# A change to a kernel

A Trainium2 kernel in Tile. Each change is traced through the code before it is run; then its result is given, and at the end why.

## The inputs

From the reference program:

~~~python
D_MODEL = 1024
BATCH = 1
SEQ = 2048
DEPTH = 1
DEC_BATCH = 8
DEC_SEQ = 8
PAST_LEN = 16384
PAGE_SIZE = 128
N_HEADS = 16
N_KV_HEADS = 4
HEAD_DIM = 64
KV_GROUP = N_HEADS // N_KV_HEADS
ATTN_WIDTH = N_HEADS * HEAD_DIM
KV_WIDTH = N_KV_HEADS * HEAD_DIM
WINDOW = 128
W_BUF = min(WINDOW, PAST_LEN)
ROPE_DIM = HEAD_DIM // 4
ROPE_THETA = 500000.0
SSD_WIDTH = 2 * D_MODEL
SSD_HEAD_DIM = 64
SSD_HEADS = SSD_WIDTH // SSD_HEAD_DIM
SSD_GROUPS = 4
SSD_HPG = SSD_HEADS // SSD_GROUPS
D_STATE = 128
CONV_WIDTH = 4
CONV_DIM = SSD_WIDTH + 2 * SSD_GROUPS * D_STATE
SSD_CHUNK = 128
N_BRANCH = 2
EPS = 1e-6
OFF_Q = ATTN_WIDTH
OFF_K = OFF_Q + KV_WIDTH
OFF_V = OFF_K + KV_WIDTH
OFF_ZA = OFF_V + ATTN_WIDTH
OFF_ZS = OFF_ZA + SSD_WIDTH
OFF_XBC = OFF_ZS + CONV_DIM
OFF_DT = OFF_XBC + SSD_HEADS
IN_DIM = OFF_DT + N_BRANCH * D_MODEL
kernel_name = "hybrid_swa_sink_ssd_gated_step"
_first_inputs = setup_inputs
_narrow_inputs = setup_inputs
~~~

The reference program's inputs, by name, type and shape:

~~~text
x_prompt: float32 [1, 2048, 1024]
x_sample: float32 [8, 8, 1024]
cache_k: float32 [1, 8, 128, 4, 64]
cache_v: float32 [1, 8, 128, 4, 64]
state_conv: float32 [1, 8, 3, 3072]
state_ssm: float32 [1, 8, 32, 64, 128]
norm_w: float32 [1, 1024]
w_in: float32 [1, 1024, 9760]
q_norm_w: float32 [1, 64]
k_norm_w: float32 [1, 64]
sinks: float32 [1, 16]
conv_w: float32 [1, 4, 3072]
conv_b: float32 [1, 3072]
dt_bias: float32 [1, 32]
A_log: float32 [1, 32]
D_skip: float32 [1, 32]
ssd_norm_w: float32 [1, 2048]
w_attn_proj: float32 [1, 1024, 1024]
w_ssd_proj: float32 [1, 2048, 1024]
w_out: float32 [1, 1024, 1024]
~~~

## The kernel

This version passes the check below. Parts that the changes do not touch are left out, as marked.

~~~python
from contextlib import ExitStack
import numpy as np
import concourse.bacc as bacc
import concourse.bass as bass
import concourse.tile as tile
from concourse import bass_utils, mybir
F32 = mybir.dt.float32
F32R = mybir.dt.float32r
AF = mybir.ActivationFunctionType
ALU = mybir.AluOpType
AX = mybir.AxisListType
PSUM = bass.MemoryType.PSUM
DRAM = bass.MemoryType.DRAM
P = 128
D = 1024
KT = D // P
TB = 512
TS = TB + 64
NT = TB // P
NH, NKV, HD, HG = 16, 4, 64, 4
EPS = 1e-6
PAST = 16384
ROPE = 16
OFF_K, OFF_V, OFF_ZA, OFF_ZS = 1024, 1280, 1536, 2560
OFF_X = 4608
OFF_B = OFF_X + 2048
OFF_C = OFF_B + 512
OFF_DT = 7680
OFF_GA = OFF_DT + 32
OFF_GS = OFF_GA + D
CONV_DIM = 3072
NEG = -3.0e38
SPLIT3 = ((0, 0), (0, 1), (1, 0))
C_ID, C_TRI, C_MASK = 0, 128, 256
C_TRIS, C_BLK, C_OH, C_MSK_S = 512, 640, 768, 776
C_END = 912
C_HALF = C_END
# ... lines 38 to 54 left out
    key = np.arange(136) - P
# ... lines 56 to 59 left out
    def rope(pos):
        ang = (pos.astype(np.float32)[:, None] * inv[None, :]).astype(np.float32).astype(np.float64)
        cs, sn = np.cos(ang), np.sin(ang)
        return np.concatenate([cs, cs, np.ones((len(pos), HD - ROPE)), -sn, sn], 1).astype(np.float32)
# ... lines 64 to 66 left out
def build(tc, nc, a, o, seq, phases=("T1", "S", "T2"), dbg=None):
    NB = seq // TB
    V, A, G, PE, SY = nc.vector, nc.scalar, nc.gpsimd, nc.tensor, nc.sync
    top = ExitStack()
    w_in = a["w_in"][0]
    dram = top.enter_context(tc.tile_pool(name="dram", bufs=1, space=DRAM))
    const = top.enter_context(tc.tile_pool(name="const", bufs=1))
    def dt_(name, shape, dtype=F32):
        return dram.tile(shape, dtype, name=name, tag=name)
    def ct_(name, shape, dtype=F32):
        return const.tile(shape, dtype, name=name, tag=name)
# ... lines 78 to 93 left out
    def dump(name, t):
        if dbg is not None and name in dbg:
            SY.dma_start(dbg[name], t)
# ... lines 97 to 122 left out
    wrow = ct_("wrow", [P, 2, 80])
    hs = ct_("hs", [P, KT, 64])
    dts = ct_("dts", [P, 32])
    wraw_p = top.enter_context(tc.tile_pool(name="wraw", bufs=2))
    cur = {}
    def split(hi, lo, src, **kw):
        A.copy(hi, src)
        V.tensor_tensor(lo, src, hi.bitcast(F32), ALU.subtract)
    def wtile(parts, width=256):
        raw = wraw_p.tile([P, KT, 256], F32, name="raw", tag="raw")
        for c, src in parts:
            n = src.shape[1]
            SY.dma_start(raw[:, :, c : c + n], src.rearrange("(k p) c -> p k c", p=P))
        hl = cur["whl"].tile([P, 2, KT, cur["w"]], F32R, name="whl", tag="whl")
        return raw, hl
    def wload(parts):
        raw, hl = wtile(parts)
        split(hl[:, 0, :, :256], hl[:, 1, :, :256], raw)
        return raw, hl
    def proj_cm(ps, hl, c0, hT, first=True, last=True):
        n = len(hT) * 3
        i = 0
        for k, ht in enumerate(hT):
            for x, y in SPLIT3:
                PE.matmul(
                    ps, hl[:, x, k, c0 : c0 + P], ht[:, y, :],
                    start=first and i == 0, stop=last and i == n - 1,
                )
                i += 1
    def proj_w(pool, hl, c0, hT, smp):
        halves = ((0, TS // 2), (TS // 2, TS // 2)) if smp else ((0, TB),)
        out = [(pool.tile([P, TB], F32, name="mm", tag="mm")[:, :n], lo, n) for lo, n in halves]
        i = 0
        for k, ht in enumerate(hT):
            for x, y in SPLIT3:
                for ps, lo, n in out:
                    PE.matmul(
                        ps, hl[:, x, k, c0 : c0 + P], ht[:, y, lo : lo + n],
                        start=i == 0, stop=i == 3 * len(hT) - 1,
                    )
                i += 1
        return out
    def proj_tm(ps, hl, n, hT, tt, m=P):
        i = 0
        for k, ht in enumerate(hT):
            for x, y in SPLIT3:
                PE.matmul(
                    ps, ht[:, x, tt * P : tt * P + m], hl[:, y, k, :n],
                    start=i == 0, stop=i == 3 * len(hT) - 1,
                )
                i += 1
    def proj_s(ps, raw, hT, k0=0, views=None, first=True, last=True):
        n = raw.shape[1]
        for k in range(n):
            for half in range(2):
                rhs = raw[:, k, half * P : half * P + P] if views is None else views(k, half)
                PE.matmul(
                    ps[64 * half : 64 * half + 64], hT[:, k0 + k, :], rhs,
                    start=first and k == 0, stop=last and k == n - 1,
                )
    def rpow(dst, src, scale, eps, tmp):
        G.tensor_scalar(tmp, src, scale, eps, ALU.mult, ALU.add)
        G.tensor_tensor(dst, tmp, mhalf[: dst.shape[0], : dst.shape[1]], ALU.pow)
    def init2():
        SY.dma_start(cst[:, C_MASK:], a["consts"][:, C_MASK:C_END])
        SY.dma_start(sink, a["sinks"][0].partition_broadcast(P))
        V.tensor_scalar(nsink, sink, -1.0, None, ALU.mult)
        for i, nm in enumerate(("q_norm_w", "k_norm_w")):
            w = a[nm][0]
            SY.dma_start(wrow[:, i, :64], w.partition_broadcast(P))
            SY.dma_start(wrow[:, i, 64:72], w[8:16].partition_broadcast(P))
            SY.dma_start(wrow[:, i, 72:80], w[0:8].partition_broadcast(P))
        V.tensor_scalar(wrow[:, 0], wrow[:, 0], 0.125, None, ALU.mult)
    def late(dst, src):
        tc.keep_in_program_order(SY.dma_start(dst, src))
    def init3(xp, trp):
        rows = xp.tile([P, 2, P], F32, name="rows3", tag="xt")
# ... lines 200 to 202 left out
        ips = trp.tile([P, 256], F32, name="tr", tag="tr")
# ... lines 204 to 215 left out
        for hl in range(2):
            late(Dcol[64 * hl : 64 * hl + 64], dv[hl].partition_broadcast(64))
    def norm_x(xt, jp, nwb, n=P):
        st = jp.tile([P, 3], F32, name="rs", tag="rs", bufs=2)[:n]
        junk = jp.tile([P, D], mybir.dt.bfloat16, name="junk", tag="junk")
        A.activation(junk[:n], xt, AF.Square, accum_out=st[:, 0:1])
        rpow(st[:, 2:3], st[:, 0:1], 1.0 / D, EPS, st[:, 1:2])
        if nwb is None:
            V.tensor_scalar(xt, xt, st[:, 2:3], None, ALU.mult)
        else:
            V.scalar_tensor_tensor(out=xt, in0=xt, scalar=st[:, 2:3], in1=nwb[:n], op0=ALU.mult, op1=ALU.mult)
    def prep_first(xp, jp, zap, trp):
        rows = jp.tile([KT, P], F32, name="rows", tag="rows")
        zz = zap.tile([P, HG, TB], F32, name="zs", tag="zs").rearrange("p (i c) t -> p i (c t)", i=2)
        xts = [xp.tile([P, D], F32, name="xt", tag="xt") if tt < 2 else zz[:, tt - 2] for tt in range(NT)]
# ... lines 231 to 233 left out
        ips = trp.tile([P, KT], F32, name="tr", tag="tr")
        PE.transpose(ips, rows, ident[:KT, :KT])
        nw = jp.tile([P, KT], F32, name="nw", tag="nw")
# ... lines 237 to 240 left out
        for k in range(KT):
            tp = trp.tile([P, TB], F32, name="tr", tag="tr")
            for tt in range(NT):
                PE.transpose(tp[:, tt * P : (tt + 1) * P], xts[tt][:, k * P : (k + 1) * P], ident)
            ht = cur["h"].tile([P, 2, TB], F32R, name="hT", tag="hT")
# ... lines 246 to 253 left out
    def prep_h(b, xp, jp, trp, nwb):
        for tt in range(NT):
            ts = slice(tt * P, (tt + 1) * P)
            xt = xp.tile([P, D], F32, name="xt", tag="xt")
            SY.dma_start(xt, a["x_prompt"][0, b * TB + tt * P : b * TB + (tt + 1) * P, :])
            norm_x(xt, jp, nwb)
            for kh in range(2):
                tp = trp.tile([P, 4, P], F32, name="tr", tag="tr")
# ... lines 262 to 264 left out
                st = xp.tile([P, 2, 4, P], F32R, name="hst", tag="hst", bufs=2)
# ... lines 266 to 268 left out
    def prep_s(xp, jp, trp, nwb):
        xsm = xp.tile([64, D], F32, name="xsm", tag="xt")
        SY.dma_start(xsm, a["x_sample"].rearrange("b t d -> (b t) d"))
        norm_x(xsm, jp, nwb, 64)
        tp = trp.tile([P, KT, 64], F32, name="tr", tag="tr")
        for k in range(KT):
            PE.transpose(tp[:, k], xsm[:, k * P : (k + 1) * P], ident[:64, :64])
        V.tensor_copy(hs, tp)
    def load_h(b, smp):
        hT = []
        for k in range(KT):
            ht = cur["h"].tile([P, 2, cur["hw"]], F32R, name="hT", tag="hT")
            SY.dma_start(ht[:, :, :TB].bitcast(F32), h_d[b][k // 4][:, k % 4])
            if smp:
                split(ht[:, 0, TB:], ht[:, 1, TB:], hs[:, k])
            hT.append(ht)
        return hT
    def za_parts(pair, hgp):
        c = OFF_ZA + pair * 512 + hgp * P
        return [(kvl * P, w_in[:, c + kvl * 256 : c + kvl * 256 + P]) for kvl in range(2)]
    def norm_rope(wk, ps, rows, n, tab, qi, nt):
        w = n * HD
        sq = wk.tile([P, TB], F32, name="sq", tag="sq", bufs=1)
        A.activation(sq[:rows, :w], ps, AF.Square)
        r = wk.tile([P, 16], F32, name="r", tag="r")
        r2 = wk.tile([P, 16], F32, name="r2", tag="r2")
        V.tensor_reduce(r[:rows, :n], sq[:rows, :w].rearrange("p (a b) -> p a b", b=HD), AX.X, ALU.add)
        rpow(r[:rows, :n], r[:rows, :n], 1.0 / HD, EPS, r2[:rows, :n])
        qn = wk.tile([P, 8, HD], F32, name="qn", tag="qn", bufs=1)
# ... lines 298 to 301 left out
        qr = wk.tile([P, 8, HD], F32, name="qr", tag="qr")
# ... lines 303 to 305 left out
        def tb(x0, x1):
            return tab[:, :, qi, x0:x1].unsqueeze(2).to_broadcast([rows, nt, h, x1 - x0])
        G.tensor_tensor(r4, q4, tb(0, 64), ALU.mult)
        t16 = wk.tile([P, 8, ROPE], F32, name="t16", tag="t16")
# ... lines 310 to 314 left out
    def masked_max(s, mx, i, sc, msk, rows):
        V.tensor_tensor_reduce(
            out=s[:rows, i, : sc.shape[1]], in0=sc, in1=msk, scale=1.0, scalar=NEG,
            op0=ALU.add, op1=ALU.max, accum_out=mx[:rows, i : i + 1],
        )
    def softmax(wk, s, mx, width, nsk, sk, n):
        ng = wk.tile([P, 4], F32, name="ng", tag="ng")
        V.scalar_tensor_tensor(out=ng[:, :n], in0=mx[:, :n], scalar=-1.0, in1=nsk, op0=ALU.mult, op1=ALU.min)
        es_ = wk.tile([P, 4], F32, name="es", tag="es")
        V.tensor_tensor(es_[:, :n], sk, ng[:, :n], ALU.add)
        A.activation(es_[:, :n], es_[:, :n], AF.Exp)
        den = wk.tile([P, 4], F32, name="den", tag="den")
# ... lines 327 to 334 left out
    def phase_t1():
        with ExitStack() as es:
            def pool(name, bufs, **kw):
                return es.enter_context(tc.tile_pool(name=name, bufs=bufs, reuse_waits="tile", **kw))
# ... lines 339 to 353 left out
            raw_dt = one.tile([P, KT, 32], F32, name="raw_dt")
            sb = min(2, NB - 1)
            KTT = kvp.tile([P, 2, NKV, 5 * P], F32R, name="KTT")
            vT = kvp.tile([P, 5, 256], F32, name="vT")
            def sample_cols(raw, dst):
                pss = mmp.tile([P, P], F32, name="mm", tag="mm")
                proj_s(pss, raw, hs)
                zt = wk.tile([P, P], F32, name="zt", tag="zt", bufs=1)
                V.tensor_copy(zt, pss)
                for d, src in dst(zt):
                    SY.dma_start(d, src)
            def za_tile(b, pair, hgp, hT, zs):
                raw, hl = wtile(za_parts(pair, hgp))
                r5 = raw.rearrange("p k (v h d) -> p k v h d", v=2, h=2)
                for hgl in range(2):
                    ov = [hl[:, i, :, hgl * P : hgl * P + P].rearrange("p k (v d) -> p k v d", v=2) for i in range(2)]
                    split(ov[0], ov[1], r5[:, :, :, hgl, :])
                for hgl in range(2):
                    ps = mmp.tile([P, TB], F32, name="mm", tag="mm")
                    proj_cm(ps, hl, hgl * P, hT)
                    th = wk.tile([P, TB], F32, name="th", tag="th", bufs=1)
                    A.activation(th, ps, AF.Tanh, scale=0.5)
                    V.scalar_tensor_tensor(
                        out=zs[:, 2 * hgp + hgl], in0=th, scalar=1.0, in1=ps, op0=ALU.add, op1=ALU.mult
                    )
                if b == sb:
                    pss = mmp.tile([P, P], F32, name="mm", tag="mm")
                    proj_s(pss, raw, hs, views=lambda k, half: r5[:, k, :, half, :])
                    zt = wk.tile([P, P], F32, name="zt", tag="zt", bufs=1)
                    V.tensor_copy(zt, pss)
                    tp = trp.tile([P, P], F32, name="tr", tag="tr")
                    PE.transpose(tp, zt, ident)
                    A.activation(zt, tp, AF.Tanh, scale=0.5)
                    V.scalar_tensor_tensor(out=zt, in0=zt, scalar=1.0, in1=tp, op0=ALU.add, op1=ALU.mult)
                    ct = pair * 4 + hgp * 2
                    SY.dma_start(zss_d[:, ct : ct + 2].rearrange("p c t -> p (c t)"), zt)
            def k_tile(b, hT, tab):
                raw, hl = wload([(0, w_in[:, OFF_K : OFF_K + 256])])
                if b > 0:
                    G.tensor_copy(KTT[:, :, :, 0:P], KTT[:, :, :, 4 * P :].bitcast(F32))
                for tp2 in range(2):
                    ps = mmp.tile([P, TB], F32, name="mm", tag="mm")
                    for j in range(2):
                        proj_tm(ps[:, j * 256 : (j + 1) * 256], hl, 256, hT, 2 * tp2 + j)
                    kr = norm_rope(wk, ps, P, 8, tab[:, 2 * tp2 : 2 * tp2 + 2], 1, 2)
                    if b == NB - 1 and tp2 == 1:
                        SY.dma_start(o["k_win_p"], kr[:, 4:].rearrange("p h d -> p (h d)"))
                    for j in range(2):
                        tt = 2 * tp2 + j
                        kd = wk.tile([P, NKV, 2, HD], F32, name="kd", tag="kd", bufs=1)
                        G.tensor_copy(kd, kr[:, 4 * j : 4 * j + 4].unsqueeze(2).to_broadcast([P, NKV, 2, HD]))
                        tr = trp.tile([P, NKV, P], F32, name="tr", tag="tr")
                        for kv in range(NKV):
                            PE.transpose(tr[:, kv], kd[:, kv].rearrange("p a d -> p (a d)"), ident)
                        ks = slice((tt + 1) * P, (tt + 2) * P)
                        A.copy(KTT[:, 0, :, ks], tr)
                        V.tensor_tensor(KTT[:, 1, :, ks], tr, KTT[:, 0, :, ks].bitcast(F32), ALU.subtract)
                if b == sb:
                    sample_cols(raw, lambda t: [(qks_d[:, 512:640], t)])
            def v_tile(b, hT):
                if b == 0:
                    SY.dma_start(raw_dt, w_in[:, OFF_DT : OFF_DT + 32].rearrange("(k p) c -> p k c", p=P))
                raw, hl = wload([(0, w_in[:, OFF_V : OFF_V + 256])])
                split(hl[:, 0, :, 256:288], hl[:, 1, :, 256:288], raw_dt)
                if b > 0:
                    G.tensor_copy(vT[:, 0], vT[:, 4])
                dtt = wk.tile([P, NT, 32], F32, name="dtt", tag="dtt", bufs=1)
                for tt in range(NT):
                    ps = mmp.tile([P, 288], F32, name="mm", tag="mm")
                    proj_tm(ps, hl, 288, hT, tt)
                    A.copy(vT[:, tt + 1], ps[:, :256])
                    V.tensor_copy(dtt[:, tt], ps[:, 256:288])
                SY.dma_start(dt_d[b], dtt)
                if b == NB - 1:
                    SY.dma_start(o["v_win_p"], vT[:, 4])
                if b == sb:
                    sample_cols(raw, lambda t: [(vn_d[:, P * f : P * f + P], t[64 * f : 64 * f + 64]) for f in range(2)])
                    psd = mmp.tile([P, 32], F32, name="mm", tag="mm")
                    for k in range(KT):
                        for f in range(2):
                            PE.matmul(psd[64 * f : 64 * f + 64], hs[:, k], raw_dt[:, k], start=k == 0, stop=k == KT - 1)
                    V.tensor_copy(dts, psd)
            def q_tile(b, kv, hT, tab):
                raw, hl = wload([(0, w_in[:, kv * 256 : kv * 256 + 256])])
                out = []
                for tp2 in range(2):
                    ps = mmp.tile([P, TB], F32, name="mm", tag="mm")
                    for j in range(2):
                        proj_tm(ps[:, j * 256 : (j + 1) * 256], hl, 256, hT, 2 * tp2 + j)
                    qr = norm_rope(wk, ps, P, 8, tab[:, 2 * tp2 : 2 * tp2 + 2], 0, 2)
                    tr = trp.tile([P, 2, 2, P], F32, name="tr", tag="tr")
                    for j in range(2):
                        for h in range(2):
                            src = qr[:, 4 * j + 2 * h : 4 * j + 2 * h + 2].rearrange("p a d -> p (a d)")
                            PE.transpose(tr[:, j, h], src, ident)
                    qT = qtp.tile([P, 2, HG, P], F32R, name="qT", tag="qT")
                    qv = qT.rearrange("p j (h a) t -> p a j h t", a=2)
                    for a in range(2):
                        ra, rb = slice(64 * a, 64 * a + 64), slice(64 - 64 * a, 128 - 64 * a)
                        A.copy(qv[ra, a], tr[ra])
                        V.tensor_tensor(qv[rb, a], tr[ra], qv[ra, a].bitcast(F32), ALU.subtract)
                    out += [qT[:, j] for j in range(2)]
                if b == sb:
                    sample_cols(raw, lambda t: [(qks_d[:, P * kv : P * kv + P], t)])
                return out
            def attn_unit(b, pair, tt, qTs, zs):
# ... lines 460 to 463 left out
                po = trp.tile([P, HG, P], F32, name="tr", tag="tr")
                for kvl in range(2):
                    kv = 2 * pair + kvl
                    s = sp.tile([P, HG, P], F32, name="s", tag="s")
                    mx = smp.tile([P, HG], F32, name="mx", tag="mx")
                    for hh in range(2):
                        sc = scp.tile([P, 2, 256], F32, name="sc", tag="sc")
# ... lines 471 to 486 left out
                    PT = ptp.tile([P, 2, HG, P], F32, name="PT", tag="PT")
                    tr = trp.tile([P, HG, P], F32, name="tr", tag="tr")
# ... lines 489 to 498 left out
                for w in ws:
                    for kvl in range(2):
# ... lines 501 to 505 left out
                        if w == ws[0] and kvl == 0:
                            tc.add_manual_dep(
# ... lines 508 to 514 left out
            nwb = one.tile([P, D], F32, name="nwb")
            halves = one.tile([P, 2, P], F32, name="halves")
            def tables(b):
# ... lines 518 to 521 left out
                tab0 = wk.tile([P, NT, 80], F32, name="tab0", tag="tab0", bufs=1)
                SY.dma_start(tab0, a["rope_p"][b * TB : (b + 1) * TB].rearrange("(t p) c -> p t c", p=P))
                tab = wk.tile([P, NT, 2, 80], F32, name="tab", tag="tab", bufs=1)
# ... lines 525 to 530 left out
            for b in range(NB):
# ... lines 532 to 534 left out
                for pair in range(2):
                    zs = zap.tile([P, HG, TB], F32, name="zs", tag="zs")
# ... lines 537 to 554 left out
    def phase_sa(oas):
        with ExitStack() as es:
            def pool(name, bufs, **kw):
                return es.enter_context(tc.tile_pool(name=name, bufs=bufs, reuse_waits="tile", **kw))
# ... lines 559 to 563 left out
            qks = one.tile([P, 10, HD], F32, name="qks")
            SY.dma_start(qks.rearrange("p h d -> p (h d)"), qks_d)
            zss = one.tile([P, 8, 64], F32, name="zss")
            SY.dma_start(zss, zss_d)
            tab0 = one.tile([P, 80], F32, name="tab0s")
            SY.dma_start(tab0, a["rope_s"])
            tabs = one.tile([P, 1, 2, 80], F32, name="tabs")
            V.tensor_tensor(tabs[:, 0], tab0.unsqueeze(1).to_broadcast([P, 2, 80]), wrow, ALU.mult)
            q = norm_rope(wk, qks[:, :8].rearrange("p h d -> p (h d)"), P, 8, tabs, 0, 1)
            QS = one.tile([64, NKV, 8, HG, 8], F32, name="QS")
            for jj in range(2):
                tr = trp.tile([64, 4, P], F32, name="tr", tag="tr")
# ... lines 576 to 589 left out
            KN = one.tile([64, NKV, 64], F32, name="KN")
            tr = trp.tile([64, 2, P], F32, name="tr", tag="tr")
# ... lines 592 to 597 left out
            po = op.tile([P, 2, 8, 32], F32, name="po", tag="po")
            for b in range(8):
                ck = wk.tile([P, 256], F32, name="ck", tag="ck")
                cv = wk.tile([P, 256], F32, name="cv", tag="cv")
                SY.dma_start(ck, a["cache_k"][0, b].rearrange("j h d -> j (h d)"))
                vn = wk.tile([8, 256], F32, name="vn", tag="vn")
                SY.dma_start(vn, vn_d[8 * b : 8 * b + 8])
                SY.dma_start(cv, a["cache_v"][0, b].rearrange("j h d -> j (h d)"))
                tr = trp.tile([64, NKV, P], F32, name="tr", tag="tr")
                for kv in range(NKV):
                    PE.transpose(tr[:, kv], ck[:, kv * HD : (kv + 1) * HD], ident)
                KC = wk.tile([64, NKV, P], F32, name="KC", tag="KC", bufs=1)
                A.copy(KC, tr)
                sc = scp.tile([P, 136], F32, name="sc", tag="sc")
# ... lines 612 to 618 left out
                s = wk.tile([P, 1, 136], F32, name="ss", tag="ss")
                mx = wk.tile([P, 4], F32, name="mx", tag="mx")
                masked_max(s, mx, 0, sc, maskS, P)
                softmax(wk, s, mx, 136, nsinkS, sinkS, 1)
                tr = trp.tile([P, 256], F32, name="tr", tag="tr")
                PE.transpose(tr[:, :P], s[:, 0, :P], ident)
                PE.transpose(tr[:8, P:], s[:, 0, P:], ident)
                PT = wk.tile([P, P], F32, name="PTs", tag="PTs")
                PTn = wk.tile([8, P], F32, name="PTn", tag="PTn")
# ... lines 628 to 641 left out
    def softplus(dst, raw, bias, rows, shape, tp, tag):
        def t(n):
            return tp.tile([rows] + shape, F32, name=n, tag=tag + n, bufs=1)
# ... lines 645 to 659 left out
    def phase_s():
        with ExitStack() as es:
            def pool(name, bufs, **kw):
                return es.enter_context(tc.tile_pool(name=name, bufs=bufs, reuse_waits="tile", **kw))
# ... lines 664 to 676 left out
            H = [pst.tile([P, 512], F32, name=f"H{g}") for g in range(4)]
            carry = pst.tile([P, 3, 24], F32, name="carry")
            V.memset(carry, 0.0)
            sb = 0
            def prompt_pieces(pieces, smp_out):
                if len(pieces) == 1:
                    return pieces
                (p0, l0, n0), (p1, l1, n1) = pieces
                V.tensor_copy(smp_out, p1[:, TB - l1 :])
                return [(p0, l0, n0), (p1[:, : TB - l1], l1, TB - l1)]
            def conv_tile(pieces, ct, out):
                raw = cp.tile([P, TB + 3], F32, name="cr", tag="cr")
                G.tensor_copy(raw[:, 0:3], carry[:, :, ct])
                acc = cp.tile([P, TB], F32, name="acc", tag="acc")
# ... lines 691 to 700 left out
                th = cp.tile([P, TB], F32, name="th", tag="th")
                A.activation(th, acc, AF.Tanh)
                V.scalar_tensor_tensor(out=out, in0=th, scalar=1.0, in1=acc, op0=ALU.add, op1=ALU.mult)
            def sample_tile(smp):
                return cp.tile([P, 2, 64], F32, name="smp", tag="smp", bufs=1) if smp else [None, None]
            def dt_block(b):
                sh = [NT, 32]
                dt = dp.tile([P] + sh, F32, name="dt", tag="dt")
                SY.dma_start(dt, dt_d[b])
                softplus(dt, dt, dtb_bc.unsqueeze(1).to_broadcast([P] + sh), P, sh, dp, "sp")
                dA = dp.tile([P] + sh, F32, name="dA", tag="dA", bufs=1)
                V.tensor_tensor(dA, dt, A_bc.unsqueeze(1).to_broadcast([P] + sh), ALU.mult)
                dA2 = dA.rearrange("p c h -> p (c h)")
                ps = trp.tile([P, 3, P], F32, name="tr", tag="tr")
                PE.matmul(ps[:, 0], tri, dA2, start=True, stop=True)
                PE.matmul(ps[:, 1], ones, dA2, start=True, stop=True)
                PE.matmul(ps[:, 2], dA2, tri, start=True, stop=True)
                acs = dp.tile([P, P], F32, name="acs", tag="acs")
                V.tensor_copy(acs, ps[:, 0])
                at = dp.tile([P, P], F32, name="at", tag="at", bufs=1)
                V.tensor_copy(at, ps[:, 2])
                SY.dma_start(ac_d[b], at)
                dec = dp.tile([P, P], F32, name="dec", tag="dec")
                A.activation(dec, ps[:, 1], AF.Exp)
                wd = dp.tile([P, P], F32, name="wd", tag="wd")
# ... lines 726 to 729 left out
            def proj_group(b, g, hT):
                xcp = xcps[(4 * b + g) % 2]
                xT = xcp.tile([P, 4, TB], F32, name="xT", tag="xT")
                BT = xcp.tile([P, TB], F32, name="BT", tag="BT")
                CT = xcp.tile([P, TB], F32, name="CT", tag="CT")
                zs = xcp.tile([P, 4, TB], F32, name="zs", tag="zs")
                cb, cc = OFF_B + P * g, OFF_C + P * g
                smp = b == sb
                _, hl = wload([(0, w_in[:, cb : cb + P]), (P, w_in[:, cc : cc + P])])
                st = sample_tile(smp)
                for i, (ct, out) in enumerate(((16 + g, BT), (20 + g, CT))):
                    pcs = prompt_pieces(proj_w(mmp, hl, i * P, hT, smp), st[:, i] if smp else None)
                    conv_tile(pcs, ct, out)
                    if smp:
                        SY.dma_start(xs_d[:, ct], st[:, i])
                for i in range(2):
                    c = 512 * g + 256 * i
                    _, hl = wload([(0, w_in[:, OFF_X + c : OFF_X + c + 256])])
                    st = sample_tile(smp)
                    for j in range(2):
                        pcs = prompt_pieces(proj_w(mmp, hl, j * P, hT, smp), st[:, j] if smp else None)
                        conv_tile(pcs, 4 * g + 2 * i + j, xT[:, 2 * i + j])
                    if smp:
                        SY.dma_start(xs_d[:, 4 * g + 2 * i : 4 * g + 2 * i + 2], st)
                for i in range(2):
                    c = 512 * g + 256 * i
                    _, hl = wload([(0, w_in[:, OFF_ZS + c : OFF_ZS + c + 256])])
                    st = sample_tile(smp)
                    for j in range(2):
                        th = cp.tile([P, TB], F32, name="th", tag="th")
                        for ps, lo, n in prompt_pieces(proj_w(mmp, hl, j * P, hT, smp), st[:, j] if smp else None):
                            A.activation(th[:, lo : lo + n], ps, AF.Tanh, scale=0.5)
                            V.scalar_tensor_tensor(
# ... lines 763 to 768 left out
            def ssd_group(b, g, xT, BT, CT, zs, dt, acs, dec, wd):
                tr = trp.tile([P, NT, P], F32, name="tr", tag="tr")
                for c in range(NT):
                    PE.transpose(tr[:, c], BT[:, c * P : (c + 1) * P], ident)
                Bt = ck.tile([P, 2, NT, P], F32R, name="Bt", tag="Bt", bufs=1)
                split(Bt[:, 0], Bt[:, 1], tr)
                pcb = trp.tile([P, NT, P], F32, name="tr", tag="tr")
                for c in range(NT):
                    sl = slice(c * P, (c + 1) * P)
                    PE.matmul(pcb[:, c], BT[:, sl], CT[:, sl], start=True, stop=True)
                cbm = ck.tile([P, NT, P], F32, name="cbm", tag="cbm")
                V.tensor_tensor(cbm, pcb, tri.unsqueeze(1).to_broadcast([P, NT, P]), ALU.mult)
                for c in range(NT):
# ... lines 782 to 784 left out
                    AB = lp.tile([P, 8, P], F32, name="AB", tag="AB")
                    SY.dma_start(AB.rearrange("p h l -> p (h l)"), ac_d[b][hc].rearrange("h l -> (h l)").partition_broadcast(P))
                    L = lp.tile([P, 8, P], F32, name="L", tag="L")
# ... lines 788 to 791 left out
                    if not first:
                        EB = lp.tile([P, 4, P], F32, name="EB", tag="EB")
# ... lines 794 to 797 left out
                        po = yop.tile([P, 4, P], F32, name="po", tag="po")
# ... lines 799 to 801 left out
                    tr = trp.tile([P, 8, 64], F32, name="tr", tag="tr")
                    for i in range(4):
                        PE.transpose(tr[:, 2 * i : 2 * i + 2].rearrange("p h d -> p (h d)"), xT[:, i, sl], ident)
                    dx = ck.tile([P, 8, 64], F32, name="dx", tag="dx")
                    wx = ck.tile([P, 8, 64], F32, name="wx", tag="wx", bufs=1)
                    V.tensor_tensor(dx, tr, dt[:, hc].unsqueeze(2).to_broadcast([P, 8, 64]), ALU.mult)
                    V.tensor_tensor(wx, tr, wd[:, hc].unsqueeze(2).to_broadcast([P, 8, 64]), ALU.mult)
                    py = yp.tile([P, 4, P], F32, name="py", tag="py")
# ... lines 810 to 812 left out
                    ws = ck.tile([P, 2, 8, 64], F32R, name="ws", tag="ws", bufs=1)
                    A.copy(ws[:, 0], wx)
                    G.tensor_tensor(ws[:, 1], wx, ws[:, 0].bitcast(F32), ALU.subtract)
                    pst_ = stp.tile([P, 8, 64], F32, name="st", tag="st")
# ... lines 817 to 821 left out
                    else:
                        hd = ck.tile([P, 8, 64], F32, name="hd", tag="hd", bufs=1)
# ... lines 824 to 835 left out
                thl = sqp.tile([P, 2, TB], F32R, name="thl", tag="thl")
                V.tensor_copy(thl[:, 0], xT[:, 0])
                V.tensor_tensor(thl[:, 1], xT[:, 0], thl[:, 0].bitcast(F32), ALU.subtract)
                pss = stp.tile([32, TB], F32, name="st", tag="st")
                for i in range(2):
                    PE.matmul(pss, onesr, thl[:, i], start=i == 0, stop=i == 1)
                sm = sqp.tile([1, TB], F32, name="sm", tag="sm")
                A.copy(sm, pss[:1])
                SY.dma_start(ss_d[b][g], sm)
            def stats(b, g):
                r = dp.tile([P, 4], F32, name="sr", tag="sr")
                SY.dma_start(r, ss_d[b][g].rearrange("o (p c) -> p (o c)", c=4))
                r2 = dp.tile([P, 4], F32, name="sr2", tag="sr2")
                rpow(r, r, 1.0 / 512, 4 * EPS, r2)
                SY.dma_start(rs_d[b][g].rearrange("(p c) -> p c", c=4), r)
# ... lines 851 to 860 left out
            for g in range(4):
                tr = trp.tile([P, 4, P], F32, name="tr", tag="tr")
                for i in range(4):
                    PE.transpose(tr[:, i], H[g][:, i * P : (i + 1) * P], ident)
                so = ck.tile([P, 4, P], F32, name="so", tag="dx")
                A.copy(so, tr)
                SY.dma_start(o["ssm_p"][8 * g : 8 * g + 8].rearrange("(i l) p n -> (l p) i n", l=2), so)
            tr = trp.tile([72, P], F32, name="tr", tag="tr")
            PE.transpose(tr, carry.rearrange("p k c -> p (k c)"), ident)
            co = ck.tile([72, P], F32, name="co", tag="co")
            V.tensor_copy(co, tr)
            SY.dma_start(o["conv_p"].rearrange("k (c p) -> (k c) p", p=P), co)
    def phase_ss(vss):
        with ExitStack() as es:
            def pool(name, bufs, **kw):
                return es.enter_context(tc.tile_pool(name=name, bufs=bufs, reuse_waits="tile", **kw))
# ... lines 877 to 881 left out
            dt = c1.tile([P, 32], F32, name="dt")
            softplus(dt, dts, dtb_bc, P, [32], c1, "sps")
            dA = c1.tile([P, 32], F32, name="dA")
            V.tensor_tensor(dA, dt, A_bc, ALU.mult)
            dAp = c1.tile([64, 2, 16], F32, name="dAp")
            V.tensor_copy(dAp, dA[:64].rearrange("p (c l) -> p l c", l=2))
            ps = trp.tile([P, 4, 64], F32, name="tr", tag="tr")
# ... lines 889 to 892 left out
            acs = c1.tile([P, 32], F32, name="acs")
            V.tensor_copy(acs, ps[:, 0, :32])
            acs2 = c1.tile([P, 16], F32, name="acs2")
# ... lines 896 to 898 left out
            at = c1.tile([32, 64], F32, name="at")
            V.tensor_copy(at, ps[:32, 2])
            SY.dma_start(acs_d, at)
            de = c1.tile([32, 8], F32, name="de")
            A.activation(de, ps[:32, 3, :8], AF.Exp)
            SY.dma_start(dec_d, de)
            dec = c1.tile([P, 16, 8], F32, name="dec")
# ... lines 906 to 910 left out
            r = c1.tile([64, 4], F32, name="r")
            wd = c1.tile([P, 32], F32, name="wd")
# ... lines 913 to 915 left out
            for g in range(4):
                cols = [512 * g + P * i for i in range(4)] + [2048 + P * g, 2560 + P * g]
                sct = wk.tile([24, 6, P], F32, name="sct", tag="a")
                xst = wk.tile([P, 6, 64], F32, name="xst", tag="b")
                zst = wk.tile([P, 4, 64], F32, name="zst", tag="f")
# ... lines 921 to 926 left out
                pad = wk.tile([P, 6, 8, 11], F32, name="pad", tag="c")
                tr = trp.tile([P, 6, 24], F32, name="tr", tag="tr")
# ... lines 929 to 932 left out
                tl = wk.tile([P, 6, 24], F32, name="tl", tag="e")
                V.tensor_copy(tl.rearrange("p i (b k) -> p i b k", b=8), pad[:, :, :, 8:11])
                cso = wk.tile([24, 6, P], F32, name="cso", tag="a")
                for lo, n in ((0, 4), (4, 2)):
                    tr = trp.tile([24, 4, P], F32, name="tr", tag="tr")
# ... lines 938 to 943 left out
                acc = wk.tile([P, 6, 64], F32, name="acc", tag="d")
# ... lines 945 to 952 left out
                th = wk.tile([P, 6, 64], F32, name="th", tag="e")
                A.activation(th, acc, AF.Tanh)
                xc = wk.tile([P, 6, 2, 64], F32, name="xc", tag="xc", bufs=1)
                for f in range(2):
                    V.scalar_tensor_tensor(out=xc[:, :, f], in0=th, scalar=1.0, in1=acc, op0=ALU.add, op1=ALU.mult)
                C = xc[:, 5, 0]
                zg = wk.tile([P, 4, 64], F32, name="zg", tag="zg", bufs=1)
                A.activation(zg, zst, AF.Tanh, scale=0.5)
                V.scalar_tensor_tensor(out=zg, in0=zg, scalar=1.0, in1=zst, op0=ALU.add, op1=ALU.mult)
                EB = wk.tile([P, 4, 64], F32, name="EB", tag="EB")
# ... lines 963 to 965 left out
                pcb = trp.tile([P, 64], F32, name="tr", tag="tr")
                PE.matmul(pcb, xc[:, 4].rearrange("p f t -> p (f t)"), C, start=True, stop=True)
                cbm = wk.tile([P, 64], F32, name="cbm", tag="cbm", bufs=1)
                V.tensor_tensor(cbm, pcb, triS2, ALU.mult)
                L = wk.tile([P, 4, 64], F32, name="L", tag="b")
# ... lines 971 to 975 left out
                tr = trp.tile([P, 8, 64], F32, name="tr", tag="tr")
# ... lines 977 to 981 left out
                dx = wk.tile([P, 4, 2, 64], F32, name="dx", tag="c")
                G.memset(dx, 0.0)
                wx = wk.tile([P, 8, 64], F32, name="wx", tag="f")
                wxs = wk.tile([P, 512], F32R, name="wxs", tag="wxs")
# ... lines 986 to 995 left out
                trb = trp.tile([P, P], F32, name="tr", tag="tr")
                PE.transpose(trb, xc[:, 4].rearrange("p f t -> p (f t)"), ident)
                Bh = wk.tile([P, P], F32R, name="Bh", tag="Bh")
                A.copy(Bh, trb)
                Bl = wk.tile([64, P], F32, name="Bl", tag="Bl")
                V.tensor_tensor(Bl, trb[:64], Bh[:64].bitcast(F32), ALU.subtract)
                py = yp.tile([P, 4, 64], F32, name="py", tag="py")
                for i in range(4):
                    PE.matmul(py[:, i], dx[:, i].rearrange("p l d -> p (l d)"), L[:, i], start=True, stop=True)
                for q in range(2):
                    bs = slice(4 * q, 4 * q + 4)
                    Beh = wk.tile([P, 4, P], F32R, name="Beh", tag="a")
                    Bel = wk.tile([64, 4, P], F32R, name="Bel", tag="AB")
# ... lines 1009 to 1011 left out
                    for i in range(4):
                        hh = slice(8 * g + 2 * i, 8 * g + 2 * i + 2)
                        h0 = wk.tile([P, 4, P], F32, name="h0", tag="h0", bufs=2)
                        SY.dma_start(h0, a["state_ssm"][0, bs, hh].rearrange("b l p n -> (l p) b n"))
                        tr = trp.tile([P, 4, P], F32, name="tr", tag="tr")
                        for b in range(4):
                            PE.transpose(tr[:, b], h0[:, b], ident)
                        if i % 2 == 0:
                            hT = wk.tile([P, 4, 2, P], F32, name="hT", tag="hTs")
                        A.copy(hT[:, :, i % 2], tr)
                        pst_ = stp.tile([P, 4, P], F32, name="st", tag="st")
# ... lines 1023 to 1029 left out
                        po = trp.tile([P, 256], F32, name="tr", tag="tr")
# ... lines 1031 to 1035 left out
                        pos = wk.tile([P, 256], F32, name="pos", tag="e")
                        A.copy(pos, po)
                        tr = trp.tile([P, 2, P], F32, name="tr", tag="tr")
# ... lines 1039 to 1043 left out
                u = wk.tile([P, 4, 64], F32, name="u", tag="d")
# ... lines 1045 to 1052 left out
                sq = wk.tile([P, 4, 64], F32, name="sq", tag="e")
                A.activation(sq, vg, AF.Square)
                prs = stp.tile([64, 1], F32, name="st", tag="st")
# ... lines 1056 to 1058 left out
            r2 = c1.tile([64, 4], F32, name="r2")
            rpow(r, r, 1.0 / 512, 4 * EPS, r2)
            SY.dma_start(rss_d, r)
            rb = wk.tile([P, 64, 4], F32, name="rb", tag="b")
# ... lines 1063 to 1067 left out
    def phase_t2():
        w_a, w_s, w_o = a["w_attn_proj"][0], a["w_ssd_proj"][0], a["w_out"][0]
        wav = w_a.rearrange("(q v h d) c -> v d q h c", q=2, v=2, h=HG)
        with ExitStack() as es:
            def pool(name, bufs, **kw):
                return es.enter_context(tc.tile_pool(name=name, bufs=bufs, reuse_waits="tile", **kw))
# ... lines 1074 to 1081 left out
            oas = one.tile([P, 8, 64], F32, name="oas")
            vss = one.tile([P, 16, 64], F32, name="vss")
            class Ring:
                def __init__(self, pools, order, first=()):
                    self.pools, self.order, self.first, self.n = pools, order, first, 0
                def tile(self, *args, **kw):
                    n, self.n = self.n, self.n + 1
                    which = self.first[n] if n < len(self.first) else self.order[n % len(self.order)]
                    return self.pools[which].tile(*args, **kw)
            mmp = Ring(mmps, (1, 0))
            op = Ring(ops, (0, 0, 1, 1, 1, 1, 1, 1, 1, 1), (0, 0) + (1,) * 16)
            def mm():
                return mmp.tile([P, TB], F32, name="mm", tag="mm")
            def wa_load(j):
                raw, hl = wtile([])
                for v in range(2):
                    for q in range(2):
                        SY.dma_start(raw[64 * v : 64 * v + 64, 4 * q : 4 * q + 4], wav[v, :, q, :, 256 * j : 256 * j + 256])
                split(hl[:, 0], hl[:, 1], raw)
                return hl
            def gate(j, off, hT, smp, ts=None, mmp=mmp):
                _, hl = wload([(0, w_in[:, off + 256 * j : off + 256 * j + 256])])
                ts_ = []
                for c in range(2):
                    t = wk.tile([P, TS], F32, name="t", tag="t") if ts is None else ts[:, c].bitcast(F32)
                    for ps, lo, n in proj_w(mmp, hl, c * P, hT, smp):
                        A.activation(t[:, lo : lo + n], ps, AF.Tanh, scale=0.5)
                    ts_.append(t)
                return ts_
            def split_load(src, smp, scale=None):
                v = ld.tile([P, TB], F32, name="v", tag="v")
                SY.dma_start(v, src)
                if scale is not None:
                    V.scalar_tensor_tensor(out=v, in0=v, scalar=scale[0], in1=scale[1], op0=ALU.mult, op1=ALU.mult)
                ot = op.tile([P, 2, TS], F32R, name="ot", tag="ot")
                split(ot[:, 0, :TB], ot[:, 1, :TB], v)
                if smp is not None:
                    split(ot[:, 0, TB:], ot[:, 1, TB:], smp)
                return ot
            order = [NB - 1] + list(range(NB - 1))
            sb = order[min(2, NB - 1)]
            def early_gates(b, hT):
                out = []
                for j in range(3 if b == order[0] else 1):
                    ts = op.tile([P, 2, TS], F32R, name="ot", tag="ot") if j else None
                    out.append(gate(j, OFF_GS, hT, b == sb, ts, mmps[0] if b == order[0] else mmp))
                return out
            for b in order:
                smp = b == sb
                W = TS if smp else TB
# ... lines 1132 to 1134 left out
                for kh in range(2):
                    os_ = []
                    for g in (2 * kh, 2 * kh + 1):
                        rb = rp.tile([P, TB], F32, name="rb", tag="rb")
# ... lines 1139 to 1145 left out
                    for j in range(4):
# ... lines 1147 to 1149 left out
                        for c in range(2):
                            pcs = proj_w(mmp, hl, c * P, os_, smp)
                            if kh == 0:
                                m = ac.tile([P, TS], F32, name="ac", tag="ac")
# ... lines 1154 to 1165 left out
                for j in range(4):
                    ts_ = gate(j, OFF_GA, hT, smp)
                    hl = wa_load(j)
                    for c in range(2):
# ... lines 1170 to 1175 left out
                        mt = op.tile([P, 2, TS], F32R, name="ot", tag="ot")
# ... lines 1177 to 1181 left out
                for j in range(4):
                    cs = slice(256 * j, 256 * j + 256)
                    _, hl = wload([(0, w_o[:, cs])])
                    for tt in range(NT + smp):
# ... lines 1186 to 1193 left out
                        x = wk.tile([P, 256], F32, name="xr", tag="xr")
                        SY.dma_start(x[:n], src)
                        y = wk.tile([P, 256], F32, name="y", tag="y")
# ... lines 1197 to 1200 left out
    cur["h"], cur["hw"] = top.enter_context(tc.tile_pool(name="h2", bufs=8, reuse_waits="tile")), TS
# ... lines 1202 to 1206 left out
NAMES = (
# ... lines 1208 to 1210 left out
def out_shapes(seq):
    return {
        "y_p": (seq, D), "y_s": (64, D), "k_win_p": (P, 256), "v_win_p": (P, 256), "conv_p": (3, CONV_DIM),
        "ssm_p": (32, 64, P), "k_win_s": (8, P, 256), "v_win_s": (8, P, 256), "conv_s": (8, 3, CONV_DIM),
        "ssm_s": (8, 32, 64, P),
    }
def kernel(**inputs):
# ... lines 1218 to 1221 left out
    a = {
        n: nc.dram_tensor(f"in_{n}_dram", v.shape, mybir.dt.from_np(v.dtype), kind="ExternalInput").ap()
# ... lines 1224 to 1226 left out
    o = {
        n: nc.dram_tensor(f"out_{i}_dram", s, F32, kind="ExternalOutput").ap() for i, (n, s) in enumerate(shapes.items())
# ... lines 1229 to 1239 left out
~~~

## The check

Each version is built for the chip and then run in the instruction-level simulator with its race detector on. The run must end, and the outputs must be finite and agree with the reference within bounds. A version can fail by a data race, a semaphore race, a deadlock, NaN or inf, wrong values, a read of memory that it has not written, or a refusal by the build. The simulator fills memory that was never written with NaN and refuses most reads of bytes that still belong to an earlier tile. Tile gives a tile its slot at its first write; tiles of one tag take their slots in the order in which the code first writes them, while other ready work may be reordered; a deadlock over slots is found when the kernel is built.

## Change 1, to the kernel above

~~~diff
--- before.py
+++ after.py
@@ -124,7 +124,7 @@
     hs = ct_("hs", [P, KT, 64])
     dts = ct_("dts", [P, 32])
     wraw_p = top.enter_context(tc.tile_pool(name="wraw", bufs=2))
-    cur = {}
+    cur, kept = {}, {}
     def split(hi, lo, src, **kw):
         A.copy(hi, src)
         V.tensor_tensor(lo, src, hi.bitcast(F32), ALU.subtract)
@@ -135,10 +135,22 @@
             SY.dma_start(raw[:, :, c : c + n], src.rearrange("(k p) c -> p k c", p=P))
         hl = cur["whl"].tile([P, 2, KT, cur["w"]], F32R, name="whl", tag="whl")
         return raw, hl
-    def wload(parts):
+    def wload(parts, key=None, keep=True):
+        if key in kept:
+            return None, reload(key)
         raw, hl = wtile(parts)
         split(hl[:, 0, :, :256], hl[:, 1, :, :256], raw)
+        if key is not None and keep:
+            store(key, hl)
         return raw, hl
+    def store(key, hl):
+        if key not in kept:
+            kept[key] = dt_("w_d" + "_".join(map(str, key)), [P, 2, KT, cur["w"]])
+            SY.dma_start(kept[key], hl.bitcast(F32))
+    def reload(key):
+        hl = cur["whl"].tile([P, 2, KT, cur["w"]], F32R, name="whl", tag="whl")
+        SY.dma_start(hl.bitcast(F32), kept[key])
+        return hl
     def proj_cm(ps, hl, c0, hT, first=True, last=True):
         n = len(hT) * 3
         i = 0
@@ -363,11 +375,16 @@
                 for d, src in dst(zt):
                     SY.dma_start(d, src)
             def za_tile(b, pair, hgp, hT, zs):
-                raw, hl = wtile(za_parts(pair, hgp))
-                r5 = raw.rearrange("p k (v h d) -> p k v h d", v=2, h=2)
-                for hgl in range(2):
-                    ov = [hl[:, i, :, hgl * P : hgl * P + P].rearrange("p k (v d) -> p k v d", v=2) for i in range(2)]
-                    split(ov[0], ov[1], r5[:, :, :, hgl, :])
+                key = ("za", pair, hgp)
+                if key in kept and b != sb:
+                    hl = reload(key)
+                else:
+                    raw, hl = wtile(za_parts(pair, hgp))
+                    r5 = raw.rearrange("p k (v h d) -> p k v h d", v=2, h=2)
+                    for hgl in range(2):
+                        ov = [hl[:, i, :, hgl * P : hgl * P + P].rearrange("p k (v d) -> p k v d", v=2) for i in range(2)]
+                        split(ov[0], ov[1], r5[:, :, :, hgl, :])
+                    store(key, hl)
                 for hgl in range(2):
                     ps = mmp.tile([P, TB], F32, name="mm", tag="mm")
                     proj_cm(ps, hl, hgl * P, hT)
@@ -388,7 +405,7 @@
                     ct = pair * 4 + hgp * 2
                     SY.dma_start(zss_d[:, ct : ct + 2].rearrange("p c t -> p (c t)"), zt)
             def k_tile(b, hT, tab):
-                raw, hl = wload([(0, w_in[:, OFF_K : OFF_K + 256])])
+                raw, hl = wload([(0, w_in[:, OFF_K : OFF_K + 256])], None if b == sb else ("k",))
                 if b > 0:
                     G.tensor_copy(KTT[:, :, :, 0:P], KTT[:, :, :, 4 * P :].bitcast(F32))
                 for tp2 in range(2):
@@ -413,8 +430,10 @@
             def v_tile(b, hT):
                 if b == 0:
                     SY.dma_start(raw_dt, w_in[:, OFF_DT : OFF_DT + 32].rearrange("(k p) c -> p k c", p=P))
-                raw, hl = wload([(0, w_in[:, OFF_V : OFF_V + 256])])
-                split(hl[:, 0, :, 256:288], hl[:, 1, :, 256:288], raw_dt)
+                raw, hl = wload([(0, w_in[:, OFF_V : OFF_V + 256])], None if b == sb else ("v",), keep=False)
+                if raw is not None:
+                    split(hl[:, 0, :, 256:288], hl[:, 1, :, 256:288], raw_dt)
+                    store(("v",), hl)
                 if b > 0:
                     G.tensor_copy(vT[:, 0], vT[:, 4])
                 dtt = wk.tile([P, NT, 32], F32, name="dtt", tag="dtt", bufs=1)
@@ -434,7 +453,7 @@
                             PE.matmul(psd[64 * f : 64 * f + 64], hs[:, k], raw_dt[:, k], start=k == 0, stop=k == KT - 1)
                     V.tensor_copy(dts, psd)
             def q_tile(b, kv, hT, tab):
-                raw, hl = wload([(0, w_in[:, kv * 256 : kv * 256 + 256])])
+                raw, hl = wload([(0, w_in[:, kv * 256 : kv * 256 + 256])], None if b == sb else ("q", kv))
                 out = []
                 for tp2 in range(2):
                     ps = mmp.tile([P, TB], F32, name="mm", tag="mm")
@@ -735,7 +754,7 @@
                 zs = xcp.tile([P, 4, TB], F32, name="zs", tag="zs")
                 cb, cc = OFF_B + P * g, OFF_C + P * g
                 smp = b == sb
-                _, hl = wload([(0, w_in[:, cb : cb + P]), (P, w_in[:, cc : cc + P])])
+                _, hl = wload([(0, w_in[:, cb : cb + P]), (P, w_in[:, cc : cc + P])], ("bc", g))
                 st = sample_tile(smp)
                 for i, (ct, out) in enumerate(((16 + g, BT), (20 + g, CT))):
                     pcs = prompt_pieces(proj_w(mmp, hl, i * P, hT, smp), st[:, i] if smp else None)
@@ -744,7 +763,7 @@
                         SY.dma_start(xs_d[:, ct], st[:, i])
                 for i in range(2):
                     c = 512 * g + 256 * i
-                    _, hl = wload([(0, w_in[:, OFF_X + c : OFF_X + c + 256])])
+                    _, hl = wload([(0, w_in[:, OFF_X + c : OFF_X + c + 256])], ("x", g, i))
                     st = sample_tile(smp)
                     for j in range(2):
                         pcs = prompt_pieces(proj_w(mmp, hl, j * P, hT, smp), st[:, j] if smp else None)
@@ -753,7 +772,7 @@
                         SY.dma_start(xs_d[:, 4 * g + 2 * i : 4 * g + 2 * i + 2], st)
                 for i in range(2):
                     c = 512 * g + 256 * i
-                    _, hl = wload([(0, w_in[:, OFF_ZS + c : OFF_ZS + c + 256])])
+                    _, hl = wload([(0, w_in[:, OFF_ZS + c : OFF_ZS + c + 256])], ("z", g, i))
                     st = sample_tile(smp)
                     for j in range(2):
                         th = cp.tile([P, TB], F32, name="th", tag="th")
~~~

### Trace

1. Hunks, in order.
- `kept` added: a Python dict from key to DRAM tile.
- `wload` gains `key` and `keep`. It may return `(None, reload(key))`, skipping the `raw` and split work, and it may call `store`.
- `store` makes a DRAM tile `w_d...` of shape `[P, 2, KT, cur["w"]]` and sends the whole `hl` to it by a DMA from SP. `reload` takes a `whl` tile and fills it whole from DRAM.
- `za_tile`: reload when kept and `b != sb`, else the old split followed by `store`.
- `k_tile`, `q_tile`: key `None` at `b == sb`, else `("k",)` or `("q", kv)`.
- - `v_tile`: key `None` at `b == sb`, else `("v",)`, with `keep=False`; the dt split and `store` run only if `raw` is there.
- `proj_group`: keys `("bc", g)`, `("x", g, i)`, `("z", g, i)`.
No PSUM bank and no hand-written semaphore changes. The tags touched are `whl`, `raw` and the new DRAM tags.

2. Is `raw` ever None where it is used? Here seq = 2048 and TB = 512, so NB = 4 and `sb = min(2, NB - 1)` = 2 in the first phase. `k_tile`: b = 0 loads and stores; b = 1 reloads with `raw` None; at b = 2 the key is None, `None in kept` is False, so it loads; b = 3 reloads. `raw` is read only in `if b == sb: sample_cols(raw, ...)`, that is b = 2, where it exists. `q_tile` follows the same pattern. In `v_tile`, `raw` is used by `sample_cols` at b = 2 only. In `za_tile`, b = 2 fails `b != sb`, so the else branch defines `raw` and `r5`; the lambda reading `r5` runs only there. `store` at b = 2 finds the key and does nothing. All four hold.

3. Does `v_tile` keep the dt columns? At b = 0, `wload(..., keep=False)` skips the store. The split into `hl[:, 0, :, 256:288]` and its low half runs, then `store(("v",), hl)`. So the DRAM copy takes all 288 columns after they are written. At b = 1 and 3 the reload returns them for `proj_tm(ps, hl, 288, hT, tt)`. At b = 2 the fresh load gives `raw`, the split runs again, and the store is a no-op. The v copy is sound.

4. Are keys and DRAM names unique? "k", "v", "q_0..3", "za_pair_hgp", "bc_g", "x_g_i" and "z_g_i" do not collide, so every `w_d` tag has one tile in the pool with `bufs=1`. No slot is waited for twice. Write and later read go through one DRAM tile, so the dependency is tracked as it is for `h_d`, `dt_d` and `qks_d`; completion is awaited by semaphore, which is what the Trainium skill's DMA page asks for a DMA that reads what an earlier one wrote.

5. Are the new operands legal? `hl.bitcast(F32)` is an SBUF source for a plain DMA on SP, F32 to F32, so no cast, which the DMA page reserves for GpSimd. `reload` writes an F32R tile through an F32 view; `load_h` has the same form, `SY.dma_start(ht[:, :, :TB].bitcast(F32), ...)`, and feeds matmuls from it. The values stored were already produced by `A.copy` and `V.tensor_tensor` into F32R, so the bits come back unchanged. Each row is a few tens of KiB at most, in contiguous runs on 128 partitions, far below 65,535 descriptors per engine.

6. Which bytes does `store` read, and who wrote them? The source is `hl.bitcast(F32)`, the whole tile `[P, 2, KT, cur["w"]]`. The assignment of `cur["w"]` is left out, but `v_tile` writes `hl[:, 0, :, 256:288]` on a tile from the same `wtile`, and `proj_tm` reads `hl[:, y, k, :288]`. The last axis is `cur["w"]`, so it is at least 288 for that tile. No printed line changes `cur["w"]` between `k_tile`, `v_tile`, `q_tile` and `za_tile`, which all draw from `cur["whl"]` under one tag.
Writers of a k tile: `split(hl[:, 0, :, :256], hl[:, 1, :, :256], raw)`, columns 0 to 255 only. Then `store(key, hl)` reads columns 0 to 287. Columns 256 to 287, in 2 × 8 runs of 32 floats (2048 bytes per partition), have no writer in this tile.

7. Does some other line write those columns first? For q, `wload` is the only writer: again 0 to 255. For za, `ov` uses `hgl * P : hgl * P + P` for hgl = 0 and 1: columns 0 to 255, then `store(key, hl)`. Only the v tile is full. In the passing code the gap was harmless: `proj_tm(..., hl, 256, ...)` reads `:256`, and `proj_cm` with `c0` = 0 or 128 reads up to 255. The whole-tile DMA is the first reader of the gap.

8. What do those bytes hold? In a slot no tile has used, they were never written and hold the simulator's NaN fill. In a slot that a v tile, or a tile of an earlier pool, held before, they still belong to that tile. At b = 0, one k, one v, four q and four za tiles (two pairs, two `hgp` each) are all stored through one rotating tag. Even when the v tile came first in its slot, the next q or za tile there leaves the v tile's dt columns in place and stores them. Thus each k, q or za store at b = 0 reads either unwritten bytes or another tile's. The order of the calls in the loop is left out, but no order avoids it.

9. Could the gap be harmless because later users ignore it? After `reload`, columns 256 to 287 of a k, q or za tile are filled from DRAM but no matmul reads them, so the outputs would keep right values if the copy were let through. The read itself is the fault, though: the check counts a read of memory not written, and the simulator refuses bytes still owned by an earlier tile. NaN would reach a DRAM buffer but no result, so a failure of the read kind is nearer than NaN in an output.

10. Remaining places. In the second phase (`proj_group`) the same `store` is used; the width there is not shown, and if it is 256 the tile is written fully by `split`. The `sb = 0` there uses `_` for `raw`, so None is harmless. Slot release: the store adds one reader to each `whl` tile, and it depends only on the split, so no cycle forms. No SBUF tile is added, so space is unchanged.

11. Weighing. Key logic, sample paths, DRAM ordering and dtypes hold. The one fault is certain on every schedule: in block 0 of the first phase, the store of a k, q or za tile reads columns 256 to 287 that in that block only a v tile writes. It is met at the first such store, well before any output is compared. The doubt left is the unseen assignment of `cur["w"]`, and whether a DMA copy of unwritten bytes is stopped. The forecast is a refused read of unwritten or stale memory.

Verdict before the run: it reads memory that it has not written, or goes out of bounds (chance of passing: 8 in 100).

### Result

The version read memory that it had not written, or went out of bounds.

~~~text
RuntimeError: Attempt to read data for sbuf tensor whl_327 (id: 50) accessed memory that's partially uninitialized
~~~

## Trying a fix

Steps 6 to 8 found this fault. whl_327 (id: 50) is a `whl` tile, and "partially uninitialized" fits columns 256 to 287 unwritten beside columns 0 to 255. Copies must carry only written columns: 256 by default, 288 for v, with `reload` matching.

~~~diff
--- before.py
+++ after.py
@@ -144,11 +144,13 @@
             store(key, hl)
         return raw, hl
-    def store(key, hl):
+    def store(key, hl, n=256):
         if key not in kept:
-            kept[key] = dt_("w_d" + "_".join(map(str, key)), [P, 2, KT, cur["w"]])
-            SY.dma_start(kept[key], hl.bitcast(F32))
+            wd_ = dt_("w_d" + "_".join(map(str, key)), [P, 2 * KT, n])
+            kept[key] = (wd_, n)
+            SY.dma_start(wd_, hl.rearrange("p i k c -> p (i k) c")[:, :, :n].bitcast(F32))
     def reload(key):
         hl = cur["whl"].tile([P, 2, KT, cur["w"]], F32R, name="whl", tag="whl")
-        SY.dma_start(hl.bitcast(F32), kept[key])
+        wd_, n = kept[key]
+        SY.dma_start(hl.rearrange("p i k c -> p (i k) c")[:, :, :n].bitcast(F32), wd_)
         return hl
     def proj_cm(ps, hl, c0, hT, first=True, last=True):
@@ -434,5 +436,5 @@
                 if raw is not None:
                     split(hl[:, 0, :, 256:288], hl[:, 1, :, 256:288], raw_dt)
-                    store(("v",), hl)
+                    store(("v",), hl, 288)
                 if b > 0:
                     G.tensor_copy(vT[:, 0], vT[:, 4])
~~~

Every key now stores exactly what its splits wrote, and the matmuls after a reload read no further: 288 columns for v, 256 elsewhere. No SBUF tile is added. The sliced view has three dimensions, like the load into `raw`. The remaining risks are how the flattened view is accepted and how the reloads, which the first fault hid, fit the dependencies through DRAM. Both resemble forms already present, so a pass is likely. Chance of passing: 85 in 100.

The patched version passed the check.

The run confirms that copying 256 columns by default and 288 for v ends the refused read, and that the flattened view and the reloads hold in the simulator; the patched version was not run on a chip. It cures the fault and gives up nothing of the change. Column 287 as the upper end rests on the left-out assignment of `cur["w"]`; the printed lines show a width of at least 288. The second-phase copies share the repaired helpers and were not tested alone.

## Why change 1 failed

The rule is the check's own: a DMA that reads SBUF bytes that were never written, as this store does, fails, whether or not a later result depends on them.

In the kernel before the change nothing read the gap: `proj_tm` takes `:256` for the k and q tiles, and `proj_cm` stops at column 255 for za.

By the code only the checker objects: on a chip the stray columns would go to DRAM and back, and no matmul reads them (not run).

The trace in hindsight. Step 6 decided it, by setting the writers of columns 0 to 255 beside a whole-tile DMA. Its 2048 bytes recount correctly for width 288, but "reads columns 0 to 287" rests on the left-out assignment of `cur["w"]`; the printed lines give only at least 288.

Step 5 is false in "The values stored were already produced by `A.copy` and `V.tensor_tensor` into F32R" for the k, q and za tiles: it holds for columns 0 to 255 only, since the whole-tile store also sends the columns beyond them, which no split of those tiles wrote, as steps 6 and 7 find.

Step 10 is false in "the store adds one reader to each `whl` tile": the early return on a kept key and `if key is not None and keep` in `wload`, the branches in `za_tile` and `v_tile`, and `if key not in kept` in `store` limit it to the first load of each key, so reloaded tiles, the block-2 tiles of the first phase and keyless loads get none. Its conclusion of no cycle is unaffected, and the pass of the patched version bears it out.

The result settles the doubt of step 11 whether a DMA copy of unwritten bytes is stopped, and agrees with a width above 256. Step 9's ranking of a refused read before NaN in an output held.

To carry over. When a change adds a whole-tile copy of a tile whose width is shared by several users, compare the columns each user writes with the columns the copy reads, even where no later consumer uses the rest.
